# A change to a kernel

A Trainium2 kernel in raw Bass. Each change is traced through the code before it is run; then its result is given, and at the end why.

## The inputs

From the reference program:

~~~python
D_MODEL = 1024
BATCH = 1
SEQ = 256
DEPTH = 1
LRU_W = 256
LRU_BLOCKS = 4
LRU_BLOCK_W = LRU_W // LRU_BLOCKS
LRU_C = 8.0
CONV_W = 4
MLSTM_HEADS = 4
MLSTM_HEAD_DIM = 64
MLSTM_W = MLSTM_HEADS * MLSTM_HEAD_DIM
MLSTM_CHUNK = 64
SB_HEADS = 4
SB_HEAD_DIM = 64
SB_W = SB_HEADS * SB_HEAD_DIM
SB_BLOCK = 128
FF = ((8 * D_MODEL // 3 + 255) // 256) * 256
EPS = 1e-6
SPLIT_SIZES = (LRU_W, LRU_W, 2 * MLSTM_W, MLSTM_W, MLSTM_W, MLSTM_HEADS, MLSTM_HEADS,
               SB_W, SB_W, SB_W, D_MODEL, D_MODEL, D_MODEL)
IN_COLS = sum(SPLIT_SIZES)
MIX_WIDTH = D_MODEL
HEAD_DIM = 64
A_WIDTH = D_MODEL // 4
B_WIDTH = D_MODEL // 2
C_WIDTH = D_MODEL // 4
A_HEADS = A_WIDTH // HEAD_DIM
B_HEADS = B_WIDTH // HEAD_DIM
C_GROUPS = C_WIDTH // HEAD_DIM
IN_COLS_2 = 2 * A_WIDTH + 3 * B_WIDTH + 2 * C_WIDTH
CHUNK = 128
MOBA_BLOCK = 256
MOBA_TOPK = 3
Q_BLK = 64
CONV_WIDTH = 31
MEM_LEN = 256
X_HEADS = 4
X_HEAD_DIM = D_MODEL // X_HEADS
D_FF = 4 * D_MODEL
def setup_inputs(seed=0):
    out = dict(first_inputs(seed))
    for name, value in second_inputs(seed + 1).items():
        if name != "x":
            out[name + "_2"] = value
    return out
def setup_inputs(seed=0):
    import zlib
    import numpy as np
    out = dict(_drawn_inputs(seed))
    spreads = {}
    factors = {'norm_mix_g': 3.277,
     'lru_ba': 8.0,
     'lru_bx': 8.0,
     'mlstm_ig_b': 8.0,
     'norm_ffn_g': 3.388,
     'gate_ln_g_2': 3.015,
     'gate_ln_b_2': 7.552,
     'b_s_2': 5.675,
     'b_dw_2': 2.877,
     'conv_gn_b_2': 5.012}
    for name, (base, spread) in spreads.items():
        noise = np.random.default_rng([zlib.crc32(name.encode()), seed]).standard_normal(out[name].shape)
        drawn = base * np.exp(spread * noise) if base else spread * noise
        out[name] = __import__('jax').numpy.asarray(drawn.astype(out[name].dtype))
    for name, factor in factors.items():
        out[name] = (out[name] * factor).astype(out[name].dtype)
    return out
~~~

## The kernel

This version passes the check below. Parts that the changes do not touch are left out, as marked.

~~~python
from contextlib import ExitStack
import math
import concourse.bass as bass
from concourse import mybir
P = 128
T = 256
TT = T // P
D = 1024
KD = D // P
F1 = 2816
F2 = 4096
NB = 512
EPS = 1e-6
RAW = 3
SPLIT = 3
ARENA = 17466
LEAD = 2
GROUP = 2048
# ... lines 19 to 36 left out
def plan_weights(w):
    groups, chunks = [], {}
    def add(key, src, row0, kts, cols, view):
        ids = []
        per = GROUP // view
        for k in range(0, kts, per):
            nk = min(per, kts - k)
            dmas = [(src, row0 + k * P, nk, d, c, n) for d, c, n in cols]
            groups.append((dmas, view, nk, max(d + n for d, _, n in cols)))
            ids.append((len(groups) - 1, list(range(k, k + nk))))
        chunks[key] = ids
    win = w["w_in"]
    for key, cols in (("lru", [(0, 0, 512)]), ("qk", [(0, 512, 512)]), ("ifsv", [(0, 1536, 8), (8, 2056, 256)]),
                      ("vo", [(0, 1024, 512)]), ("sqk", [(0, 1544, 512)])):
        add(key, win, 0, KD, cols, NB)
    for c in range(6):
        add(("gate", c), win, 0, KD, [(0, 2312 + c * NB, NB)], NB)
    for b, name in enumerate(("w_out_lru", "w_out_mlstm", "w_out_sb")):
        add(("branch", b), w[name], 0, 2, [(0, 0, D)], D)
    for key, row in (("wo_top", 0), ("wo_bottom", 4 * P)):
        for c in range(2):
            add((key, c), w["w_o"], row, 4, [(0, c * NB, NB)], NB)
    n1 = F1 // 256
    for c in range(n1 + 1):
        if c < n1:
            add(("up1", c), w["w_ffn_in"], 0, KD, [(0, c * 256, 256), (256, F1 + c * 256, 256)], NB)
        if c >= 1:
            add(("down1", c - 1), w["w_ffn_out"], (c - 1) * 256, 2, [(0, 0, D)], D)
    def add_kv(c):
        add(("kv", c), w["w_xkv_2"], 0, KD, [(0, c * NB, NB)], NB)
    add_kv(0)
    for key, c in (("zc", 2048), ("q2", 512), ("k2", 1024), ("za", 0), ("v2", 1536)):
        add(key, w["w_in_2"], 0, KD, [(0, c, NB)], NB)
    for c in range(1, 3):
        add_kv(c)
    for key, row in (("mix_top", 0), ("mix_bottom", 4 * P)):
        for c in range(2):
            add((key, c), w["w_out_2"], row, 4, [(0, c * NB, NB)], NB)
    add_kv(3)
    for c in range(2):
        add(("xq", c), w["w_xq_2"], 0, KD, [(0, c * NB, NB)], NB)
    for c in range(2):
        add(("xo", c), w["w_xo_2"], 0, KD, [(0, c * NB, NB)], NB)
    n2 = F2 // NB
    for c in range(n2 + 1):
        if c < n2:
            add(("up2", c), w["w_ff1_2"], 0, KD, [(0, c * NB, NB)], NB)
        if c >= 1:
            add(("down2", c - 1), w["w_ff2_2"], (c - 1) * NB, 4, [(0, 0, D)], D)
    return groups, chunks
class Semaphores:
    def __init__(self, new):
# ... lines 89 to 103 left out
        self.gate_w = new("gate_w")
        self.gate_w_zero = new("gate_w_zero")
        self.gn_mean = new("gn_mean")
        self.gn_sd = new("gn_sd")
        self.gn_sq = new("gn_sq")
        self.gn_t = new("gn_t")
        self.gn_var = new("gn_var")
        self.gn_y = new("gn_y")
        self.gn_z = new("gn_z")
        self.hid_a = new("hid_a")
        self.hid_h = new("hid_h")
        self.hid_hl = new("hid_hl")
        self.hid_t = new("hid_t")
        self.ident = new("ident")
        self.if_rows = new("if_rows")
        self.if_turned = new("if_turned")
        self.ifsv_in = new("ifsv_in")
        self.kv_in = new("kv_in")
        self.lam_e = new("lam_e")
        self.ln_in = new("ln_in")
# ... lines 124 to 131 stand in the diff
        self.lru_in = new("lru_in")
        self.lru_sqrt = new("lru_sqrt")
        self.lru_t = new("lru_t")
        self.lru_tg = new("lru_tg")
        self.lru_z = new("lru_z")
        self.m_bc = new("m_bc")
        self.m_conv = new("m_conv")
        self.m_e = new("m_e")
        self.m_e_masked = new("m_e_masked")
        self.m_p = new("m_p")
        self.m_qk = new("m_qk")
        self.m_s = new("m_s")
        self.m_stab = new("m_stab")
        self.m_tanh = new("m_tanh")
        self.m_turned = new("m_turned")
        self.m_y = new("m_y")
        self.m_yb = new("m_yb")
        self.mem_in = new("mem_in")
        self.merge = new("merge")
        self.merged = new("merged")
# ... lines 152 to 186 left out
        self.w_high = new("w_high")
        self.w_used = new("w_used")
# ... lines 189 to 193 left out
        self.x_max = new("x_max")
# ... lines 195 to 214 left out
def two_blocks(nc, w, out):
    groups, chunks = plan_weights(w)
    n_groups = len(groups)
    ctx = ExitStack()
    with ctx:
# ... lines 220 to 223 left out
        raw = [sb(f"raw{s}", [P, GROUP]) for s in range(RAW)]
        high = [sb(f"high{s}", [P, GROUP], F32R) for s in range(SPLIT)]
        low = [sb(f"low{s}", [P, GROUP], F32R) for s in range(SPLIT)]
# ... lines 227 to 308 left out
        q2 = carve(4, T)
        k2 = carve(4, T)
        v2 = carve(TT, NB)
        zg = carve(TT, NB)
        vn = carve(TT, T)
        dist = carve(DIAG)
        glu = carve(2, T + DW_TAPS - 1)
        cv = carve(2, T)
        cx = carve(2 * T)
        cs = carve(2 * T)
        ln_g = carve(T)
        ln_b = carve(T)
        top[0] = attn
        post_junk = carve(TT, D)
        top[0] = attn
        x_p = carve(4, TT, T)
        x_pt = carve(4, TT, T)
        x_q = carve(KD, T)
        bank = [ctx.enter_context(nc.psum_tensor(f"bank{i}", [P, NB], F32)) for i in range(8)]
        sem = Semaphores(lambda name: ctx.enter_context(nc.semaphore(name)))
# ... lines 329 to 340 stand in the diff
        def split_of(kt, is_mem):
            if is_mem:
                return hid_h[kt // 4][:, kt % 4, :], hid_l[kt // 4][:, kt % 4, :]
            return act_h[:, kt, :], act_l[:, kt, :]
        def branch_of(b):
            return (hid1_h[b], hid1_l[b]) if b < 2 else (act_h[:, 4:6, :], act_l[:, 4:6, :])
        def hidden_of(c, first_ffn):
            return (hid1_h[c % 2], hid1_l[c % 2]) if first_ffn else (hid_h[c % 2], hid_l[c % 2])
        def col(name, i=0):
            return vec[:, VEC_OFF[name] + i:VEC_OFF[name] + i + 1]
        def f32(ap):
            return ap.bitcast(F32)
        def in2(ap):
            return ap.rearrange("p (a b) -> p a b", a=2)
        TURN_BANK = (4, 5, 6, 7), (5, 6, 7, 4)
        NORM_GAIN = ["norm_mix_g", "norm_ffn_g", "pre_mix_g_2", "mem_g_2", "pre_x_g_2", "pre_ffn_g_2"]
        X_READY_END = 4 + 4 + 2 + 3 * TT
        FINAL, POST = 6, 7
        SQRT_2_PI = math.sqrt(2 / math.pi)
        block = ctx.enter_context(nc.Block())
        class Count:
            def __init__(self):
                self.steps, self.counts, self.used, self.pairs = 0, {}, 0, 0
# ... lines 364 to 369 left out
            def pair(self, back=0):
                i = 2 * ((self.pairs - 1 - back) % 2)
                return bank[i], bank[i + 1]
            def groups_of(self, key, mode):
                for g, kts in chunks[key]:
                    yield g, kts
                    self.used += 1
                self.pairs += {"W": 2, "F": 0}.get(mode, 1)
        @block.sync
        def _(sp):
            sp.dma_start(vec_rows[0:KD, :], w["norm_mix_g"].rearrange("(r c) -> r c", c=P)).then_inc(sem.gain_in, 16)
            sp.dma_start(x[:, 1, :], w["x"][P:T, :]).then_inc(sem.x1_in, 16)
            for g, (dmas, view, nk, width) in enumerate(groups):
                if g == RAW:
                    for name, n in VEC_A[1:]:
                        sp.dma_start(vec_rows[VEC_OFF[name]:VEC_OFF[name] + n, :], w[name].rearrange("(r c) -> r c", c=P))\
                          .then_inc(sem.vec_in, 16)
                    sp.dma_start(dw_rows[0:DW_ROWS, :], w["w_dw_2"].rearrange("(r c) -> r c", c=P)).then_inc(sem.dw_in, 16)
                    for i, name in enumerate(("mlstm_ig_b", "mlstm_fg_b")):
                        sp.dma_start(if_bias[:, i:i + 1], w[name].rearrange("(a b) -> a b", b=1)).then_inc(sem.bias_in, 16)
                if g == RAW + 2:
                    sp.wait_ge(sem.gate_w_zero, 1)
                    for i, name in enumerate(("lru_wa", "lru_wx")):
                        for k in range(4):
# ... lines 394 to 400 stand in the diff
                                 src[row:row + n * P, c:c + cw].rearrange("(k p) n -> p k n", p=P))\
                      .then_inc(raw_in[g % RAW], 16)
            for t in range(TT):
                sp.wait_ge(sem.x_ready, X_READY_END - TT + 1 + t)
                sp.dma_start(out[t * P:(t + 1) * P, :], x[:, t, :]).then_inc(sem.stored, 16)
            sp.wait_ge(sem.stored, 16 * TT)
# ... lines 407 to 424 stand in the diff
                    pool.tensor_scalar(v, sums[:, t, 0:1], sums[:, t, 1:2], EPS, ALU.add, ALU.add)\
                        .then_inc(sem.pool_step, 1)
                else:
                    pool.tensor_scalar(v, sums[:, t, 0:1], EPS, None, ALU.add).then_inc(sem.pool_step, 1)
                pool.wait_ge(sem.pool_step, me.step())
                pool.tensor_tensor(rstd[:, 2 * k + t:2 * k + t + 1], v, neg_half[:, 0:1], ALU.pow)\
                    .then_inc(sem.rstd, 1)
            def setup():
                pool.memset(ident[:, :], 0.0).then_inc(sem.pool_step, 1)
                pool.wait_ge(sem.pool_step, me.step())
                pool.affine_select(out=ident[:, :], in_=ident[:, :], compare_op=ALU.not_equal, fill=1.0, base=0,
                                   pattern=[[-1, P]], channel_multiplier=1).then_inc(sem.ident, 1)
                pool.memset(neg_half[:, :], -0.5).then_inc(sem.pool_step, 1)
                pool.wait_ge(sem.pool_step, me.step())
            def constants():
                pool.memset(gate_w[0], 0.0)
                pool.memset(gate_w[1], 0.0).then_inc(sem.gate_w_zero, 1)
                pool.memset(neg_tri, -1.0).then_inc(sem.pool_step, 1)
                pool.wait_ge(sem.pool_step, me.step())
                pool.affine_select(out=neg_tri, in_=neg_tri, compare_op=ALU.is_ge, fill=0.0, base=0,
# ... lines 445 to 480 left out
                          allow_small_or_imprecise_dtypes=True).then_inc(sem.pool_step, 1)
                pool.wait_ge(sem.pool_step, me.step())
                for a in (0, 2 * P):
                    pool.affine_select(out=dist[:, a:a + P], in_=dist[:, a:a + P], compare_op=ALU.is_ge,
                                       fill=-1e30, base=0, pattern=[[-1, P]], channel_multiplier=1)\
                        .then_inc(sem.dist, 1)
            def ln_rstd():
                pool.wait_ge(sem.ln_stat, me.seen("ln_stat", 2))
                v = tiny[:, 17:20:2]
                pool.tensor_scalar(v, v, EPS, None, ALU.add).then_inc(sem.pool_step, 1)
                pool.wait_ge(sem.pool_step, me.step())
                pool.tensor_tensor(rstd[:, 24:26], v, neg_half[:, 0:2], ALU.pow).then_inc(sem.ln_rstd, 1)
            def merge_1():
                for c in range(2):
                    for t in range(TT):
                        pool.wait_ge(sem.merge, 4 + 2 * c + t + 1)
                        m = xn[:, t, c * NB:(c + 1) * NB]
                        pool.tensor_tensor(m, m, share_1[2 * c + t], ALU.add).then_inc(sem.merged_1, 1)
            def post_norm(i):
# ... lines 500 to 574 stand in the diff
            me = Count()
            split = [0]
            def f(dst, src, func, **k):
                return act.activation(dst, src, func, **k)
            def split_high(upto):
                while split[0] < min(upto, n_groups):
                    g = split[0]
                    split[0] += 1
                    act.wait_ge(raw_in[g % RAW], arrived(g))
                    if g >= SPLIT:
                        act.wait_ge(sem.w_used, g - SPLIT + 1)
                    f(part(high, g), part(raw, g), ACT.Copy).then_inc(sem.w_high, 1)
            def setup():
                act.dma_start(x[:, 0, :], w["x"][0:P, :]).then_inc(sem.x_in, 16)
            def load_row(name):
                act.dma_start(row_g[:, :], w[name].partition_broadcast(P)).then_inc(sem.row_in, 16)
            def gain_0():
                act.wait_ge(sem.gain_turned, 1)
                f(vec[:, 0:KD], bank[4][:, 0:KD], ACT.Copy).then_inc(sem.vec_out, 1)
                act.wait_ge(sem.vec_out, me.seen("vec_out"))
# ... lines 595 to 638 left out
            def norm_split(n):
                if n != 3:
                    act.wait_ge(sem.w_used, me.used)
# ... lines 642 to 651 left out
            def copy_pair(d0, d1, done, scale=1.0, func=ACT.Copy):
                act.wait_ge(sem.w_used, me.used)
# ... lines 654 to 663 left out
            def ifsv_in():
                act.wait_ge(sem.w_used, me.used)
# ... lines 666 to 668 left out
            def vo_in():
                act.wait_ge(sem.w_used, me.used)
# ... lines 671 to 673 left out
            def sqk_in():
                act.wait_ge(sem.w_used, me.used)
# ... lines 676 to 739 left out
            def high_of_branch(b):
                act.wait_ge((sem.y_a, sem.y_b, sem.y_c)[b], 1)
                if b == 2:
                    act.wait_ge(sem.w_used, me.used)
                f(flat(branch_of(b)[0]), flat(y[:, 2 * b:2 * b + 2, :]), ACT.Copy).then_inc(sem.act_h, 1)
            def turn_merged(c):
                if c == 0:
                    act.wait_ge(sem.w_used, me.used)
# ... lines 748 to 751 left out
            def hidden1(c):
                act.wait_ge(sem.w_used, me.used)
                b0, _ = me.pair()
# ... lines 755 to 757 left out
            def hidden2(c):
                act.wait_ge(sem.w_used, me.used)
# ... lines 760 to 769 left out
            def qk2_in(i):
                d = (q2, k2)[i]
# ... lines 772 to 778 left out
            def zc_in():
                act.wait_ge(sem.w_used, me.used)
# ... lines 781 to 805 left out
            def post_in(c):
                for t, b in enumerate(me.pair()):
                    if c == 1 and t == 0:
                        act.wait_ge(sem.tile0_used, me.seen("tile0_used"))
                    else:
                        act.wait_ge(sem.w_used, me.used)
                    square(b[:, :], t, c, post_junk[:, t, c * NB:(c + 1) * NB], sem.post_sum)
            def post_acc():
                for t in range(TT):
                    if t == 0:
                        act.wait_ge(sem.tile0_used, me.seen("tile0_used"))
                    else:
                        act.wait_ge(sem.w_used, me.used)
# ... lines 819 to 822 left out
            def x_exp(i):
                for h in (2 * i, 2 * i + 1):
                    act.wait_ge(sem.x_max, me.seen("x_max"))
# ... lines 826 to 834 left out
            def x_out(i):
                act.wait_ge(sem.w_used, me.used)
# ... lines 837 to 839 left out
            def ahead_of(key, mode, hold=False):
                for g, _ in me.groups_of(key, mode):
                    if not (hold and g == chunks[key][-1][0]):
                        split_high(g + LEAD + 1)
            def ahead_of_half(key, i):
                split_high(chunks[key][i][0] + LEAD + 1)
                me.used += 1
                me.pairs += i
# ... lines 848 to 853 left out
            ahead_of("lru", "C")
            copy_pair(lru_x[:, :, 3:], lru_g, sem.lru_in)
            vectors()
            ahead_of("qk", "C")
            copy_pair(m_x[:, 0:2, 3:], m_x[:, 2:4, 3:], sem.qk_in)
            ahead_of("ifsv", "T")
            ifsv_in()
            if_rows()
            ahead_of("vo", "T")
            vo_in()
            lru_gates()
            ahead_of("sqk", "C")
# ... lines 866 to 868 left out
            ahead_of(("gate", 0), "T")
            gate_in(0)
            lru_scan()
            ahead_of(("gate", 1), "T")
            gate_in(1)
            ahead_of(("gate", 2), "T")
# ... lines 875 to 877 left out
            ahead_of(("gate", 3), "T")
# ... lines 879 to 883 left out
            ahead_of(("gate", 4), "T")
# ... lines 885 to 887 left out
            ahead_of(("gate", 5), "T")
            gate_in(5)
            high_of_branch(2)
            for b in range(3):
                ahead_of(("branch", b), "W")
            for c in range(2):
                turn_merged(c)
                ahead_of(("wo_top", c), "T")
            for c in range(2):
                ahead_of(("wo_bottom", c), "T")
            norm(1)
            n1 = F1 // 256
            for c in range(n1 + 1):
                if c < n1:
                    ahead_of(("up1", c), "C")
                    hidden1(c)
                if c >= 1:
                    ahead_of(("down1", c - 1), "F")
            norm_stat(FINAL)
            norm_stat(2)
            ahead_of(("kv", 0), "C")
            norm_split(2)
            kv_in(0)
            ahead_of("zc", "C")
            zc_in()
            ahead_of("q2", "C")
            qk2_in(0)
            ahead_of("k2", "C")
            qk2_in(1)
            spatial_w_out()
            ahead_of("za", "T")
            moba_exp(0)
            ahead_of_half("v2", 0)
            za_in()
            ahead_of_half("v2", 1)
            moba_exp(1)
            copy_pair(v2[:, 0, :], v2[:, 1, :], sem.v2_in)
            ahead_of_half(("kv", 1), 0)
            moba_turned(0)
            ahead_of_half(("kv", 1), 1)
            kv_in(1)
            high_of_bank(1, bank[4], sem.mo_o)
            ahead_of(("kv", 2), "T")
# ... lines 931 to 934 left out
            ahead_of(("mix_top", 0), "T")
# ... lines 936 to 938 left out
            ahead_of(("mix_top", 1), "T")
            high_of_bank(2, bank[5], sem.mo_o)
            for c in range(2):
                ahead_of(("mix_bottom", c), "T")
                post_in(c)
            norm_stat(4)
            ahead_of(("kv", 3), "T")
            norm_split(4)
            kv_in(3)
            ahead_of(("xq", 0), "C")
            xq_in(0)
            ahead_of_half(("xq", 1), 0)
            x_exp(0)
            ahead_of_half(("xq", 1), 1)
# ... lines 953 to 958 left out
            for c in range(2):
                ahead_of(("xo", c), "T", hold=c == 1)
                post_in(c)
            norm_stat(5)
            split_high(me.used + LEAD)
            norm_split(5)
            n2 = F2 // NB
            for c in range(n2 + 1):
                if c < n2:
                    ahead_of(("up2", c), "C")
                    hidden2(c)
                if c >= 1:
                    ahead_of(("down2", c - 1), "F")
            post_acc()
        @block.vector
        def _(dve):
            me = Count()
            split = [0]
            stt, ts, tt = dve.scalar_tensor_tensor, dve.tensor_scalar, dve.tensor_tensor
            MUL, ADD, SUB, MAX, MIN = ALU.mult, ALU.add, ALU.subtract, ALU.max, ALU.min
            def split_low(upto):
# ... lines 980 to 991 stand in the diff
                dve.memset(m_v[:, :, :, 64:65], 1.0)
                dve.memset(ones4[0:4], 1.0).then_inc(sem.dve_step, 1)
                dve.wait_ge(sem.dve_step, me.step())
            def vectors():
                dve.wait_ge(sem.lam_e, me.seen("lam_e"))
                e, s_, p_, q_ = tiny[:, 2:4], tiny[:, 4:6], tiny[:, 6:8], tiny[:, 14:16]
                ts(s_, e, 2.0, None, ADD).then_inc(sem.dve_step, 1)
                dve.wait_ge(sem.dve_step, me.step())
                dve.reciprocal(s_, s_).then_inc(sem.dve_step, 1)
                dve.wait_ge(sem.dve_step, me.step())
                tt(s_, s_, e, MUL).then_inc(sem.dve_step, 1)
                dve.wait_ge(sem.dve_step, me.step())
                tt(p_, s_, s_, MUL).then_inc(sem.dve_step, 1)
                dve.wait_ge(sem.dve_step, me.step())
                ts(q_, p_, 1 / 15, None, MUL).then_inc(sem.dve_step, 1)
                dve.wait_ge(sem.dve_step, me.step())
                for k in (13, 11, 9, 7, 5, 3):
                    stt(q_, q_, 1 / k, p_, ADD, MUL).then_inc(sem.dve_step, 1)
                    dve.wait_ge(sem.dve_step, me.step())
# ... lines 1011 to 1024 left out
            def norm_split(n):
                for q in range(4):
                    dve.wait_ge(sem.act_h, me.seen("act_h"))
                    for k in range(2):
                        kt = 2 * q + k
                        h_, l_ = split_of(kt, n == 3)
                        ins = stt(l_, bank[4 + q][:, k * T:(k + 1) * T], col(NORM_GAIN[n], kt), f32(h_), MUL, SUB)
# ... lines 1032 to 1059 left out
            def if_rows():
# ... lines 1061 to 1066 left out
                stt(r[0], r[0], 0.0, r[2], MIN, SUB).then_inc(sem.dve_step, 1)
# ... lines 1068 to 1070 left out
                tt(r[1], r[1], r[3], SUB).then_inc(sem.dve_step, 1)
# ... lines 1072 to 1074 left out
                tt(r[5], r[3], r[4], ADD).then_inc(sem.m_stab, 1)
# ... lines 1076 to 1090 left out
            def mlstm_out():
                dve.wait_ge(sem.m_y, me.seen("m_y"))
                dve.wait_ge(sem.vo_in, me.seen("vo_in", 2))
                for t in range(TT):
# ... lines 1095 to 1100 left out
                    tt(den, den, cols[:, 1, t, :], MAX).then_inc(sem.dve_step, 1)
# ... lines 1102 to 1105 left out
                    tt(out_t, b[:, :, 0:64], den.unsqueeze(2).broadcast_to([P, 4, 64]), MUL).then_inc(sem.dve_step, 1)
                    dve.wait_ge(sem.dve_step, me.step())
                    stt(m_tmp[:, t, :], m_o[:, t, :], 1.0, m_tmp[:, t, :], ADD, MUL).then_inc(sem.m_yb, 1)
            def lru_scan():
# ... lines 1110 to 1116 left out
                tt(l_s, l_s, l_u, MUL).then_inc(sem.dve_step, 1)
# ... lines 1118 to 1123 left out
                tt(xa, lru_g, lru_g, MUL).then_inc(sem.dve_step, 1)
# ... lines 1125 to 1127 left out
                tt(xa, xa, lru_g, MUL).then_inc(sem.lru_gelu, 1)
# ... lines 1129 to 1136 left out
            def low_of_branch(b):
                dve.wait_ge(sem.act_h, me.seen("act_h"))
                h_, l_ = branch_of(b)
                tt(flat(l_), flat(y[:, 2 * b:2 * b + 2, :]), f32(flat(h_)), SUB).then_inc(sem.act_hl, 1)
            def merge(b):
                for c in range(2):
                    if c == 0:
                        dve.wait_ge(sem.half_used, me.seen("half_used"))
                    else:
                        dve.wait_ge(sem.w_used, me.used)
# ... lines 1147 to 1151 left out
                    if b == 2:
                        if c == 1:
                            turn_merged(0)
                        for t in range(TT):
# ... lines 1156 to 1158 left out
                            tt(m, m, share_2[2 * c + t], ADD).then_inc(sem.merged, 1)
            def low_of_bank(q, scale=1.0, b=None):
                dve.wait_ge(sem.act_h, me.seen("act_h"))
                stt(flat(act_l[:, 2 * q:2 * q + 2, :]), (b or bank[4 + q])[:, :], scale,
                    f32(flat(act_h[:, 2 * q:2 * q + 2, :])), MUL, SUB).then_inc(sem.act_hl, 1)
# ... lines 1164 to 1169 left out
            def wait_tile(t, split):
                if split and t == 0:
                    dve.wait_ge(sem.tile0_used, me.seen("tile0_used"))
                else:
                    dve.wait_ge(sem.w_used, me.used)
            def add_x(c):
                for t, b in enumerate(me.pair()):
                    wait_tile(t, c == 1)
                    o = x[:, t, c * NB:(c + 1) * NB]
                    tt(o, b[:, :], o, ADD).then_inc(sem.x_ready, 1)
            def add_acc():
                for t in range(TT):
                    wait_tile(t, True)
                    for c in range(2):
                        o = x[:, t, c * NB:(c + 1) * NB]
                        tt(o, bank[4 + 2 * t + c][:, :], o, ADD).then_inc(sem.x_ready, 1)
            def hidden1(c):
# ... lines 1187 to 1193 left out
                tt(flat(hl), h_val, f32(flat(hh)), SUB).then_inc(sem.hid_hl, 1)
                dve.wait_ge(sem.hid_hl, me.seen("hid_hl"))
            def hidden2(c):
                for b in range(2):
                    dve.wait_ge(sem.hid_t, me.seen("hid_t"))
                    tt(h_val, h_act, h_act, MUL).then_inc(sem.hid_a, 1)
                    dve.wait_ge(sem.hid_h, me.seen("hid_h"))
                    hl = flat(hid_l[c % 2][:, 2 * b:2 * b + 2, :])
                    tt(hl, h_val, f32(flat(hid_h[c % 2][:, 2 * b:2 * b + 2, :])), SUB).then_inc(sem.hid_hl, 1)
# ... lines 1203 to 1210 left out
            def ln_apply():
                dve.wait_ge(sem.ln_rstd, me.seen("ln_rstd"))
                dve.wait_ge(sem.ln_in, me.seen("ln_in", 32))
                for t in range(TT):
                    ts(vn[:, t, :], zg[:, t, T:2 * T], tiny[:, 16 + 2 * t:17 + 2 * t], rstd[:, 24 + t:25 + t],
                            SUB, MUL).then_inc(sem.dve_step, 1)
                    dve.wait_ge(sem.dve_step, me.step())
                    tt(vn[:, t, :], vn[:, t, :], ln_g, MUL).then_inc(sem.dve_step, 1)
                    dve.wait_ge(sem.dve_step, me.step())
                    tt(vn[:, t, :], vn[:, t, :], ln_b, ADD).then_inc(sem.vn, 1)
# ... lines 1221 to 1264 left out
            def group_mean():
                dve.wait_ge(sem.gn_mean, me.seen("gn_mean"))
                tt(cx, flat(cv), bank[6][:, :], SUB).then_inc(sem.dve_step, 1)
                dve.wait_ge(sem.dve_step, me.step())
                tt(cs, cx, cx, MUL).then_inc(sem.gn_sq, 1)
            def group_norm():
# ... lines 1271 to 1273 left out
                tt(cx, cx, cs, MUL).then_inc(sem.dve_step, 1)
# ... lines 1275 to 1281 left out
            def group_norm_low():
                dve.wait_ge(sem.act_h, me.seen("act_h"))
                stt(flat(act_l[:, 6:8, :]), cx, 0.5, f32(flat(act_h[:, 6:8, :])), MUL, SUB).then_inc(sem.act_hl, 1)
            def gain(b, t, c):
# ... lines 1286 to 1289 left out
                tt(xn[:, t, cut], b[:, :], row_g[:, cut], MUL).then_inc(sem.zg, 1)
# ... lines 1291 to 1301 left out
                    add_normed(i, t)
            def post_acc(i):
                for t in range(TT):
                    for c in range(2):
                        gain(bank[4 + 2 * t + c], t, c)
                    add_normed(i, t)
            def x_max(i):
                for h in (2 * i, 2 * i + 1):
                    dve.wait_ge(sem.x_s, me.seen("x_s"))
                    dve.tensor_reduce(neg_max[:, 2 * h:2 * h + 2], in2(bank[4 + h][:, :]), AX.X, MAX, negate=True)\
                        .then_inc(sem.x_max, 1)
            def x_norm(i):
                for h in (2 * i, 2 * i + 1):
                    dve.wait_ge(sem.x_p, me.seen("x_p"))
                    dve.reciprocal(soft[:, 2 * h:2 * h + 2], soft[:, 2 * h:2 * h + 2]).then_inc(sem.dve_step, 1)
                    dve.wait_ge(sem.dve_step, me.step())
                    for t in range(TT):
                        ins = ts(x_p[:, h, t, :], x_p[:, h, t, :], soft[:, 2 * h + t:2 * h + t + 1], None, MUL)
                    ins.then_inc(sem.x_n, 1)
            def ahead_of(key, mode, hold=False):
                for g, _ in me.groups_of(key, mode):
                    if not (hold and g == chunks[key][-1][0]):
                        split_low(g + LEAD + 1)
            setup()
            norm_diag(0)
            split_low(1)
            norm_split(0)
            ahead_of("lru", "C")
            lru_conv()
            vectors()
            ahead_of("qk", "C")
            ahead_of("ifsv", "T")
            if_rows()
            ahead_of("vo", "T")
            ahead_of("sqk", "C")
            mlstm_cols()
            mlstm_qk()
            ahead_of(("gate", 0), "T")
            lru_scan()
            mlstm_scores()
            ahead_of(("gate", 1), "T")
            mlstm_out()
            ahead_of(("gate", 2), "T")
            sb_scores()
            ahead_of(("gate", 3), "T")
            for b in range(2):
                low_of_branch(b)
            ahead_of(("gate", 4), "T")
            norm(3)
            ahead_of(("gate", 5), "T")
            low_of_branch(2)
            for b in range(3):
                ahead_of(("branch", b), "W", hold=b != 1)
                merge(b)
            ahead_of(("wo_top", 0), "T")
            turn_merged(1)
            ahead_of(("wo_top", 1), "T")
            for c in range(2):
                ahead_of(("wo_bottom", c), "T", hold=c == 1)
                add_x(c)
            norm_diag(1)
            split_low(me.used + LEAD)
            norm_split(1)
            n1 = F1 // 256
            for c in range(n1 + 1):
                if c < n1:
                    ahead_of(("up1", c), "C")
                    hidden1(c)
                if c >= 1:
                    ahead_of(("down1", c - 1), "F")
# ... lines 1372 to 1374 left out
            ahead_of(("kv", 0), "C")
            norm_split(2)
            ahead_of("zc", "C")
            zc_in()
            ahead_of("q2", "C")
            conv_dw(0, 8)
            ahead_of("k2", "C")
            conv_dw(8, 17)
            ahead_of("za", "T")
# ... lines 1384 to 1386 left out
            ahead_of("v2", "T")
# ... lines 1388 to 1391 left out
            conv_dw(24, 28)
            ahead_of(("kv", 1), "C")
            conv_dw(28, DW_TAPS)
            conv_bias()
            moba_norm(1)
            ahead_of(("kv", 2), "T")
            low_of_bank(1, b=bank[4])
            group_mean()
            spatial()
            low_of_bank(0, b=bank[7])
            group_norm()
            ahead_of(("mix_top", 0), "T")
            group_silu()
            group_norm_low()
            ahead_of(("mix_top", 1), "T")
            low_of_bank(2, b=bank[5])
            ahead_of(("mix_bottom", 0), "T")
            post_first()
            ahead_of(("mix_bottom", 1), "T")
            post_last(0)
            norm_diag(4)
            ahead_of(("kv", 3), "T")
            norm_split(4)
            for c in range(2):
                ahead_of(("xq", c), "C")
            for i in range(2):
                x_max(i)
                x_norm(i)
            x_out()
            ahead_of(("xo", 0), "T")
            post_first()
            ahead_of(("xo", 1), "T", hold=True)
            post_last(1)
            norm_diag(5)
            split_low(me.used + LEAD)
            norm_split(5)
            n2 = F2 // NB
            for c in range(n2 + 1):
                if c < n2:
                    ahead_of(("up2", c), "C")
                    hidden2(c)
                if c >= 1:
                    ahead_of(("down2", c - 1), "F")
            post_acc(2)
        @block.tensor
        def _(pe):
            me = Count()
            def mm(dst, lhs, rhs, start=True, stop=True, loose=True):
                return pe.matmul(dst, lhs, rhs, start=start, stop=stop, skip_group_check=loose)
            def mm3(dst, lhs_h, lhs_l, rhs_h, rhs_l, start, stop):
                mm(dst, lhs_l, rhs_h, start, False)
                mm(dst, lhs_h, rhs_l, False, False)
                return mm(dst, lhs_h, rhs_h, False, stop)
            def products(key, mode, c=0, width=NB, fresh=False, tile0=False, first=True, last=True, kt0=0, is_mem=False,
                         between=None, back_first=False):
                parity = me.pairs % 2
                ids = chunks[key]
                n_kt = sum(len(kts) for _, kts in ids)
# ... lines 1450 to 1456 stand in the diff
                    if back_first:
                        tiles = tiles[2:] + tiles[:2]
                    order = [(j, kt, t) for j, kt in tiles for t in range(TT)]
                    if by_tile:
                        order = [(j, kt, t) for t in range(TT) for j, kt in tiles]
                    for j, kt, t in order:
                        s0 = kt == 0 and first
                        s1 = kts[-1] == n_kt - 1 and kt == tiles[-1][1] and last
                        tok = slice(t * P, (t + 1) * P)
                        if fresh and t == 0 and kt % 2 == 0:
                            pe.wait_ge(sem.act_hl, me.seen("act_hl"))
                        if mode == "F":
                            in_h, in_l = (half[:, kt, :] for half in hidden_of(c, key[0] == "down1"))
                        else:
                            in_h, in_l = split_of(kt0 + kt, is_mem)
                        if mode == "T":
                            ins = mm3(bank[2 * parity + t][:, 0:width], in_h[:, tok], in_l[:, tok],
                                      wh[:, j, 0:width], wl[:, j, 0:width], s0, s1)
                        elif mode == "C":
                            for i in (2 * t, 2 * t + 1):
                                ch = slice(i * P, (i + 1) * P)
                                o = (i % 2) * T
                                ins = mm3(bank[2 * parity + i // 2][:, o:o + T], wh[:, j, ch], wl[:, j, ch],
                                          in_h, in_l, s0 and o == 0, s1)
                        else:
                            for n in range(2):
                                ins = mm3(bank[4 + 2 * t + n][:, :], in_h[:, tok], in_l[:, tok],
                                          wh[:, j, n * NB:(n + 1) * NB], wl[:, j, n * NB:(n + 1) * NB], s0, s1)
                        if by_tile and t == 0 and s1:
                            ins.then_inc(sem.tile0_used, 1)
                    ins.then_inc(sem.w_used, 1)
# ... lines 1488 to 1494 stand in the diff
                            pe.wait_ge(sem.merge, 4 * (b - 1) + 2 * n + 2)
                        elif n:
                            pe.wait_ge(sem.gate_in, 12)
                        cut = slice(n * NB, (n + 1) * NB)
                        for t in range(TT):
                            tok = slice(t * P, (t + 1) * P)
                            for kt in kts:
                                in_h, in_l = branch_of(b)
                                ins = mm3(bank[2 * ((parity + n) % 2) + t][:, :], in_h[:, kt, tok], in_l[:, kt, tok],
                                          wh[:, kt, cut], wl[:, kt, cut], kt == 0, kt == kts[-1])
                        ins.then_inc((sem.half_used, sem.w_used)[n], 1)
            def turn(dst, src):
                n = src.shape[0]
                return pe.transpose(dst, src, ident[0:n, 0:n])
            def keep_warm(n, spare=5):
                for i in range(n):
                    mm(bank[spare][:, 0:P], ident[:, :], ident[:, :])
            def gain_0():
                pe.wait_ge(sem.ident, me.seen("ident"))
# ... lines 1514 to 1622 left out
            def moba_scores(i):
                if i == 1:
                    pe.wait_ge(sem.mo_sc, me.seen("mo_sc", 4))
                for h in range(4 * i, 4 * i + 4):
# ... lines 1627 to 1630 left out
                    mm(b[:, 0:P], q2[q, h // 2, 0:P], k2[q, h // 2, 0:P])
                    mm(b[:, P:DIAG], q2[q, h // 2, P:T], k2[q, h // 2, :], start=False).then_inc(sem.mo_s, 1)
# ... lines 1633 to 1638 left out
            def moba_values(i, b):
                for h in range(4):
                    ins = weighted(b[:, (h // 2) * T:(h // 2 + 1) * T], v2, pt, 4 * i + h, h, h < 2)
# ... lines 1642 to 1682 left out
            products("lru", "C", fresh=True)
            vectors()
            products("qk", "C")
            pe.wait_ge(sem.lru_in, 2)
            products("ifsv", "T", width=264)
            if_rows()
            pe.wait_ge(sem.qk_in, 2)
            products("vo", "T")
            lru_gates()
            pe.wait_ge(sem.ifsv_in, 2)
            products("sqk", "C")
            mlstm_cols()
            pe.wait_ge(sem.vo_in, 2)
            products(("gate", 0), "T")
            mlstm_scores()
            pe.wait_ge(sem.sqk_in, 2)
            products(("gate", 1), "T")
            mlstm_out()
            pe.wait_ge(sem.gate_in, 2)
            products(("gate", 2), "T")
# ... lines 1703 to 1705 left out
            products(("gate", 3), "T")
            sb_sums()
            pe.wait_ge(sem.gate_in, 6)
            products(("gate", 4), "T")
# ... lines 1710 to 1714 left out
            products(("gate", 5), "T")
# ... lines 1716 to 1719 left out
            for c in range(2):
                turn_merged(c)
                pe.wait_ge(sem.merge, 10 + 2 * c)
                products(("wo_top", c), "T", fresh=c == 0, last=False)
            for c in range(2):
                products(("wo_bottom", c), "T", kt0=4, fresh=c == 0, tile0=c == 1, first=False)
            norm()
            n1 = F1 // 256
            for c in range(n1 + 1):
                if c < n1:
                    if c >= 2:
                        pe.wait_ge(sem.hid_a, c - 1)
                    products(("up1", c), "C", fresh=c == 0)
                if c >= 1:
                    pe.wait_ge(sem.hid_hl, c)
                    products(("down1", c - 1), "F", c - 1, tile0=c == n1, first=c == 1, last=c == n1)
            products(("kv", 0), "C", is_mem=True)
            norm()
            products("zc", "C", fresh=True)
            pe.wait_ge(sem.kv_in, 2)
            products("q2", "C")
            pe.wait_ge(sem.zc_in, 1)
            products("k2", "C")
# ... lines 1743 to 1745 left out
            products("za", "T")
            pe.wait_ge(sem.qk2_in, 4)
            moba_scores(1)
            products("v2", "T")
# ... lines 1750 to 1752 left out
            products(("kv", 1), "C", is_mem=True)
# ... lines 1754 to 1758 left out
            products(("kv", 2), "T", is_mem=True)
# ... lines 1760 to 1767 left out
            products(("mix_top", 0), "T", last=False)
# ... lines 1769 to 1771 left out
            products(("mix_top", 1), "T", last=False)
            pe.wait_ge(sem.mo_t, me.seen("mo_t", 4))
            moba_values(1, bank[5])
            for c in range(2):
                products(("mix_bottom", c), "T", kt0=4, fresh=c == 0, tile0=c == 1, first=False, back_first=c == 0)
            pe.wait_ge(sem.zg, 2)
            products(("kv", 3), "T", is_mem=True)
            norm()
            products(("xq", 0), "C", fresh=True)
            pe.wait_ge(sem.kv_in, 8)
            products(("xq", 1), "C", between=lambda: x_scores(0))
# ... lines 1783 to 1787 left out
            for c in range(2):
                products(("xo", c), "T", fresh=c == 0, tile0=c == 1)
            keep_warm(WARM[1])
            norm()
            n2 = F2 // NB
            for c in range(n2 + 1):
                if c < n2:
                    if c >= 2:
                        pe.wait_ge(sem.hid_a, F1 // 256 + 2 * (c - 1))
                    products(("up2", c), "C", fresh=c == 0)
                if c >= 1:
                    pe.wait_ge(sem.hid_hl, F1 // 256 + 2 * c)
                    products(("down2", c - 1), "F", c - 1, tile0=c == n2, first=c == 1, last=c == n2)
# ... lines 1801 to 1805 left out
_FLAT = {name for name, _ in VEC_A} | {"w_dw_2"}
# ... lines 1807 to 1824 left out
~~~

## The check

Each version is built for the chip and then run in the instruction-level simulator with its race detector on. The run must end, and the outputs must be finite and agree with the reference within bounds. A version can fail by a data race, a semaphore race, a deadlock, NaN or inf, wrong values, a read of memory that it has not written, or a refusal by the build. The simulator fills memory that was never written with NaN and refuses most reads of bytes that still belong to an earlier tile.

## Change 1, to the kernel above

~~~diff
--- before.py
+++ after.py
@@ -124,8 +124,7 @@
         self.ln_rstd = new("ln_rstd")
         self.ln_stat = new("ln_stat")
         self.log_f = new("log_f")
-        self.low_by_dve = new("low_by_dve")
-        self.low_by_pool = new("low_by_pool")
+        self.w_low = new("w_low")
         self.lru_cols = new("lru_cols")
         self.lru_conv = new("lru_conv")
         self.lru_gelu = new("lru_gelu")
@@ -329,12 +328,6 @@
         raw_in = [ctx.enter_context(nc.semaphore(f"raw_in{s}")) for s in range(RAW)]
         def arrived(g):
             return 16 * sum(len(groups[i][0]) for i in range(g % RAW, g + 1, RAW))
-        def by_pool(g):
-            return g % 2 == 1 and g != 1
-        def low_sem(g):
-            return sem.low_by_pool if by_pool(g) else sem.low_by_dve
-        def before(g):
-            return sum(by_pool(i) == by_pool(g) for i in range(g + 1))
         def part(tiles, g):
             _, view, nk, width = groups[g]
             return tiles[g % len(tiles)][:, :].rearrange("p (k n) -> p k n", n=view)[:, 0:nk, 0:width]
@@ -394,7 +387,7 @@
                             q = 64 * (k % 2)
                             sp.dma_start(gate_w[i][q:q + 64, k // 2, q:q + 64], w[name][k]).then_inc(sem.gate_w, 16)
                 if g >= RAW:
-                    sp.wait_ge(low_sem(g - RAW), before(g - RAW))
+                    sp.wait_ge(sem.w_low, g - RAW + 1)
                 tile = part(raw, g)
                 for src, row, n, d, c, cw in dmas:
                     sp.dma_start(tile[:, 0:n, d:d + cw],
@@ -407,18 +400,6 @@
         @block.gpsimd
         def _(pool):
             me = Count()
-            split = [0]
-            def split_low(upto):
-                while split[0] < min(upto, n_groups):
-                    g = split[0]
-                    split[0] += 1
-                    if not by_pool(g):
-                        continue
-                    pool.wait_ge(sem.w_high, g + 1)
-                    if g >= SPLIT:
-                        pool.wait_ge(sem.w_used, g - SPLIT + 1)
-                    pool.tensor_tensor(part(low, g), part(raw, g), f32(part(high, g)), ALU.subtract)\
-                        .then_inc(sem.low_by_pool, 1)
             def rsqrt(k, t, halves):
                 v = var[:, 2 * k + t:2 * k + t + 1]
                 if halves:
@@ -500,75 +481,23 @@
                 for t in range(TT):
                     pool.wait_ge(sem.post_sum, me.seen("post_sum", 2 if i == 2 else 3 - 2 * t))
                     rsqrt(POST + i, t, True)
-            def ahead_of(key, mode, hold=False):
-                for g, _ in me.groups_of(key, mode):
-                    if not (hold and g == chunks[key][-1][0]):
-                        split_low(g + LEAD + 1)
             setup()
             norm(0)
             constants()
-            ahead_of("lru", "C")
-            ahead_of("qk", "C")
-            ahead_of("ifsv", "T")
-            ahead_of("vo", "T")
-            ahead_of("sqk", "C")
             mlstm_cols()
-            ahead_of(("gate", 0), "T")
-            ahead_of(("gate", 1), "T")
-            ahead_of(("gate", 2), "T")
             strict(sem.sb_sp, sem.sb_masked)
-            ahead_of(("gate", 3), "T")
             strict(sem.sb_a, sem.sb_a_masked)
             norm(3)
-            ahead_of(("gate", 4), "T")
-            ahead_of(("gate", 5), "T")
-            for b in range(3):
-                ahead_of(("branch", b), "W")
-                if b == 1:
-                    merge_1()
-            for c in range(2):
-                ahead_of(("wo_top", c), "T")
-            for c in range(2):
-                ahead_of(("wo_bottom", c), "T")
+            merge_1()
             norm(1)
-            n1 = F1 // 256
-            for c in range(n1 + 1):
-                if c < n1:
-                    ahead_of(("up1", c), "C")
-                if c >= 1:
-                    ahead_of(("down1", c - 1), "F")
             norm(FINAL)
             norm(2)
-            ahead_of(("kv", 0), "C")
             block2_masks()
-            ahead_of("zc", "C")
-            ahead_of("q2", "C")
-            ahead_of("k2", "C")
-            ahead_of("za", "T")
             ln_rstd()
-            ahead_of("v2", "T")
-            ahead_of(("kv", 1), "C")
-            ahead_of(("kv", 2), "T")
-            for c in range(2):
-                ahead_of(("mix_top", c), "T")
-            for c in range(2):
-                ahead_of(("mix_bottom", c), "T")
             post_norm(0)
             norm(4)
-            ahead_of(("kv", 3), "T")
-            for c in range(2):
-                ahead_of(("xq", c), "C")
-            for c in range(2):
-                ahead_of(("xo", c), "T", hold=c == 1)
             post_norm(1)
             norm(5)
-            split_low(me.used + LEAD)
-            n2 = F2 // NB
-            for c in range(n2 + 1):
-                if c < n2:
-                    ahead_of(("up2", c), "C")
-                if c >= 1:
-                    ahead_of(("down2", c - 1), "F")
             post_norm(2)
         @block.scalar
         def _(act):
@@ -980,12 +909,10 @@
                 while split[0] < min(upto, n_groups):
                     g = split[0]
                     split[0] += 1
-                    if by_pool(g):
-                        continue
                     dve.wait_ge(sem.w_high, g + 1)
                     if g >= SPLIT:
                         dve.wait_ge(sem.w_used, g - SPLIT + 1)
-                    tt(part(low, g), part(raw, g), f32(part(high, g)), SUB).then_inc(sem.low_by_dve, 1)
+                    tt(part(low, g), part(raw, g), f32(part(high, g)), SUB).then_inc(sem.w_low, 1)
             def setup():
                 dve.memset(lru_x[:, :, 0:3], 0.0)
                 dve.memset(m_x[:, :, 0:3], 0.0)
@@ -1450,7 +1377,7 @@
                 for g, kts in me.groups_of(key, mode):
                     if between and kts[0]:
                         between()
-                    pe.wait_ge(low_sem(g), before(g))
+                    pe.wait_ge(sem.w_low, g + 1)
                     wh, wl = part(high, g), part(low, g)
                     by_tile = tile0 and kts[-1] == n_kt - 1
                     tiles = list(enumerate(kts))
@@ -1488,7 +1415,7 @@
             def branch_products(b):
                 parity = me.pairs % 2
                 for g, kts in me.groups_of(("branch", b), "W"):
-                    pe.wait_ge(low_sem(g), before(g))
+                    pe.wait_ge(sem.w_low, g + 1)
                     wh, wl = part(high, g), part(low, g)
                     for n in range(2):
                         if b:
~~~

### Trace

1. The diff in order.
- Semaphores: `low_by_dve` and `low_by_pool` become one `w_low`.
- Helpers `by_pool`, `low_sem`, `before` are removed.
- sync: the reload of `raw[g % 3]` waits `w_low >= g - RAW + 1`.
- gpsimd: `split_low`, `ahead_of` and all their calls go. `merge_1()` is called once and the other calls keep their order.
- vector: `split_low` no longer skips odd groups; each subtract into `low[g % 3]` increments `w_low`.
- tensor: `products` and `branch_products` wait `w_low >= g + 1`.

2. Names and counts. `w_low` has one incrementing engine, VectorE, which takes groups in order, one increment each. Group 0 gives 1, group 89 gives 90. `pe.wait_ge(sem.w_low, g + 1)` therefore means that low part g is done. No second incrementer exists, so a semaphore race on it closes.

3. Raw slots. Group 3 reuses raw0 and waits `w_low >= 1`, the subtract of group 0. That subtract came after `dve.wait_ge(sem.w_high, g + 1)`, so ScalarE's read of raw0 is covered too. For g = 50 the wait is 48, group 47, same slot 2. This closes.

4. Low slots. Group 3 overwrites low0 after `w_used >= 1`; group 50 after 48. The inputs are SBUF float32 tiles and the float32 view of `high`, already used by this VectorE `tt` for even groups. Legal.

5. gpsimd without its group waits. Does anything lose its order? `merge_1` has `pool.wait_ge(sem.merge, 4 + 2 * c + t + 1)`. `ln_rstd` waits `ln_stat`, `post_norm` waits `post_sum`. `block2_masks()` writes `dist` in the arena; it used to follow groups of `kv 0`, but it still follows `norm(2)`. The waits inside `norm` are left out, though its statistics come from ScalarE's `norm_stat(2)`, after the first block's last down product has been added to `x`. Nothing printed opens a race. The bodies of `mlstm_cols` and `strict` are left out.

6. Group numbers, needed for the VectorE waits. `lru` to `sqk` are 0..9; gates 10..21; branches 22, 23, 24; `wo_top` 25, 26; `wo_bottom` 27, 28; the first feed-forward has 22 + 11 = 33 groups, 29..61. `kv 0` is 62, 63; `zc` 64, 65; `q2` 66, 67; `k2` 68, 69; `za` 70, 71; `v2` 72, 73; `kv 1` 74, 75; `kv 2` 76, 77; `mix_top` 78, 79; `mix_bottom` 80, 81; `kv 3` 82, 83; `xq 0` 84, 85; `xq 1` 86, 87; `xo 0` 88, 89.

7. What `ahead_of` now asks of VectorE. At group g it calls `split_low(g + LEAD + 1)`, so it splits g+2, which needs `w_high >= g + 3` and `w_used >= g`. For odd g these waits are new on VectorE: g+2 was odd and was gpsimd's.
- First trips: g=0 splits 1 and 2. g=1 splits 3, needing `w_used >= 1` and `w_high >= 4`. ScalarE's `ahead_of("lru", "C")` calls `split_high(4)` before any wait on later VectorE work. Closes.

8. Branches and `wo`. Branch 0 (22) holds. Branch 1 (23) splits 24 and 25: `w_used >= 22` and 23, the latter met in `merge(0)`. ScalarE runs the three branches with `ahead_of` alone. Branch 2 holds; `wo_top 0` (25) splits 26 and 27, needing `w_used` 24 and 25. ScalarE's `turn_merged(0)` needs VectorE work already inside `merge(2)`. Closes.

9. First feed-forward, middle trip c=5: up is 43, 44, down is 45. At 43 VectorE splits 45 (`w_used >= 43`, down 3 used). At 44 it splits 46 (`w_used >= 44`); tensor's up 5 waits `hid_a >= 4`, given by `hidden1(3)`. At 45 it splits 47, `w_used >= 45`, already implied by `hidden1(5)`. The period is 3 groups, so both parities occurred before. Closes.

10. `v2` to `mix_bottom`. At 73 VectorE needs `w_high >= 76`. ScalarE supplies it in `ahead_of_half("v2", 1)`, after `moba_exp(0)` and `za_in`, before `moba_exp(1)`. At 75 it needs 78, supplied after `moba_turned(0)`. At 77 it needs `w_used >= 77`, with tensor lines 1754 to 1758 left out. VectorE lines 1384 to 1386 and 1388 to 1391 are also left out, so these points are not fully closable; nothing printed shows a cycle.

11. `xq 1`. Does ScalarE reach its high part without waiting on VectorE? Its order is:
- `ahead_of_half(("xq", 1), 0)`: `split_high(86 + 3)`, groups through 88, `w_high` = 89;
- `x_exp(0)`: begins with `act.wait_ge(sem.x_max, me.seen("x_max"))`;
- `ahead_of_half(("xq", 1), 1)`: `split_high(90)`, which makes high part 89 and `w_high` = 90.

VectorE's order is `for c in range(2): ahead_of(("xq", c), "C")`, then `x_max(0)`. At 86 it splits 88, `w_high >= 89`, met. At 87 it calls `split_low(90)`, and group 89 is now its own: `dve.wait_ge(sem.w_high, 90)`.

12. Testing the cycle. ScalarE will not raise `w_high` to 90 until `x_exp(0)` passes, which needs `x_max >= 1`. The printed increment of `x_max` is in VectorE's `x_max(i)`, behind `ahead_of(("xq", 1), "C")`. VectorE is stopped inside that call. Could an earlier call have split high 89? Before it the largest bound is 89, which stops at group 88. ScalarE's queue is strict FIFO by the Trainium skill's TensorE page, so the later Copy cannot overtake the wait. The cycle holds on every schedule. Before the change, 89 was odd and `if by_pool(g): continue` let VectorE go on to `x_max(0)`.

13. The rest. The second `xq 1` group on tensor calls `x_scores(0)` and needs `w_low >= 88`, already given, so tensor does not cause the stop. gpsimd has no part in it. `xo` and the second feed-forward are never reached.

14. Weighing. Slot reuse, counts and operands hold, and gpsimd's lost waits show no printed race. The certain fault is at group 89: VectorE waits for `w_high` 90, ScalarE for `x_max`, each behind the other. The left-out lines around `kv 1` and `kv 2` could only bring another cycle of the same kind sooner. The forecast is a deadlock.

Verdict before the run: it deadlocks (chance of passing: 3 in 100).

### Result

The version deadlocked.

~~~text
DeadlockException: Deadlock detected!
simulate(): machine quiescent with 60 timeline(s) still parked — deadlock:
  core 0 I-1116: parked on SemWait { wait: SyncWait { sync_type: semaphore, id: 204, ant_name: Some("x_max"), wait_mode: sem_ge_imm, wait_value: Some(1), wait_reg: None }, receive_overhead_ns: 8 }
  core 0 I-2189: parked on SemWait { wait: SyncWait { sync_type: semaphore, id: 197, ant_name: Some("w_high"), wait_mode: sem_ge_imm, wait_value: Some(90), wait_reg: None }, receive_overhead_ns: 11 }
  core 0 I-286: parked on SemWait { wait: SyncWait { sync_type: semaphore, id: 138, ant_name: Some("w_low"), wait_mode: sem_ge_imm, wait_value: Some(90), wait_reg: None }, receive_overhead_ns: 0 }
  core 0 I-470: parked on SemWait { wait: SyncWait { sync_type: semaphore, id: 174, ant_name: Some("post_sum"), wait_mode: sem_ge_imm, wait_value: Some(7), wait_reg: None }, receive_overhead_ns: 35 }
[cut]
~~~

## Trying a fix

Steps 11 and 12 found this: I-1116 is ScalarE at `x_max` 1 in `x_exp(0)`, and I-2189 is VectorE at `w_high` 90 for group 89. Sync's `w_low` 90 and gpsimd's `post_sum` 7 only follow. The repair must put VectorE's first maxima before that split.

~~~diff
--- before.py
+++ after.py
@@ -1341,8 +1341,9 @@
             norm_split(4)
             for c in range(2):
-                ahead_of(("xq", c), "C")
+                ahead_of(("xq", c), "C", hold=c == 1)
             for i in range(2):
                 x_max(i)
                 x_norm(i)
+                split_low(me.used + LEAD)
             x_out()
             ahead_of(("xo", 0), "T")
~~~

With group 87 held, VectorE reaches `x_max(0)`; `x_scores(0)` needs only `w_low` 88. After `x_norm(0)`, `me.used` is 88, so `split_low(90)` makes group 89, while ScalarE is past `x_exp(0)`. The second call adds nothing. `xo` and the second feed-forward keep matching split orders on both engines. The remaining risk is a race from gpsimd's lost waits or a wait in left-out lines, which the deadlock may have hidden. A pass is likely. Chance of passing: 88 in 100.

The patched version passed the check.

The run confirms that the cycle is gone; the patched version was not run on a chip. The patch cures it, giving up the early split of group 89, now behind `x_norm(0)`. "The repair must put" is false: moving `split_high(90)` before ScalarE's `x_exp(0)` would also break the cycle. "needs only `w_low` 88" is false: `between()` precedes that wait, after group 86's wait for 87. Placing `w_low` 90 at sync and ScalarE past `x_exp(0)` rests partly on left-out lines.

## Why change 1 failed

The deciding rule comes from the code and a skill page: the streams of ScalarE and VectorE are strict FIFO, and a wait in one holds all behind it. In the passing kernel gpsimd's own wait for high part 89 blocked no `x_max`, because that work stands in VectorE's stream. On a chip the failing version would hang too (not run).

The trace in hindsight. Steps 11 and 12 decided it and hold.

Steps 5, 10 and 14 left doubts on omitted lines. The stop at group 89 settles that no earlier cycle occurs around `kv 1` and `kv 2`. The patched version leaves gpsimd as change 1 made it and passes, so the check finds no race from the removed gpsimd waits; for the chip that is not settled.

To carry over. When work moves onto another engine's in-order stream, take each wait it brings and check that its producer can reach the increment without something that stands later in the receiving stream. Do this especially where one engine splits a look-ahead in halves around a dependent step and the receiver does not.
